# A change to a kernel

A Trainium2 kernel in raw Bass. Each change is traced through the code before it is run; then its result is given, and at the end why.

## The inputs

From the reference program:

~~~python
D_MODEL = 1024
BATCH = 1
SEQ = 256
DEPTH = 1
HEAD_DIM = 64
NSA_HEADS = 8
NSA_GROUPS = 2
NSA_REP = NSA_HEADS // NSA_GROUPS
CMP_BLOCK = 32
CMP_STRIDE = 16
CMP_HIDDEN = 256
SEL_BLOCK = 64
SEL_TOPK = 16
NSA_WINDOW = 512
NSA_QBLOCK = 128
SWA_HEADS = 8
SWA_KV_HEADS = 2
SWA_REP = SWA_HEADS // SWA_KV_HEADS
SWA_WINDOW = 128
SWA_QBLOCK = 128
D_FF = 4 * D_MODEL
NUM_BUCKETS = 32
MAX_DISTANCE = 1024
N_BIAS_HEADS = NSA_HEADS + SWA_HEADS
RMS_EPS = 1e-6
NSA_Q_DIM = NSA_HEADS * HEAD_DIM
NSA_KV_DIM = NSA_GROUPS * HEAD_DIM
SWA_Q_DIM = SWA_HEADS * HEAD_DIM
SWA_KV_DIM = SWA_KV_HEADS * HEAD_DIM
IN_SIZES = (NSA_Q_DIM,) + (NSA_KV_DIM,) * 6 + (3 * NSA_HEADS, SWA_Q_DIM, SWA_KV_DIM, SWA_KV_DIM, D_MODEL, D_MODEL)
IN_DIM = int(sum(IN_SIZES))
IN_OFFSETS = tuple(int(o) for o in np.cumsum(IN_SIZES)[:-1])
EPS = 1e-6
POOL_WINDOWS = (2, 4, 8, 16)
POOL_GROUPS = 4
POOL_WIDTH = D_MODEL // 2
POOL_GROUP_DIM = POOL_WIDTH // POOL_GROUPS
DN_HEADS = 8
CONV_WIDTH = 4
def setup_inputs(seed=0):
    out = dict(first_inputs(seed))
    for name, value in second_inputs(seed + 1).items():
        if name != "x":
            out[name + "_2"] = value
    return out
def setup_inputs(seed=0):
    import zlib
    import numpy as np
    out = dict(_drawn_inputs(seed))
    spreads = {}
    factors = {'attn_sinks': 6.288, 'dn_norm_w_2': 4.043, 'ffn_norm_w_2': 2.957}
    for name, (base, spread) in spreads.items():
        noise = np.random.default_rng([zlib.crc32(name.encode()), seed]).standard_normal(out[name].shape)
        drawn = base * np.exp(spread * noise) if base else spread * noise
        out[name] = jnp.asarray(drawn.astype(out[name].dtype))
    for name, factor in factors.items():
        out[name] = (out[name] * factor).astype(out[name].dtype)
    return out
~~~

## The kernel

This version passes the check below. Parts that the changes do not touch are left out, as marked.

~~~python
import concourse.bass as bass
from concourse import mybir
from contextlib import ExitStack
T = 256
D = 1024
UNITS = 457
class Sem:
    def __init__(self, handle):
        self.handle = handle
        self.value = 0
    def add(self, n):
        self.value += n
# ... lines 13 to 29 left out
    def do(self, fn, after=(), signal=True):
# ... lines 31 to 69 left out
def program(nc, I, out, tap=None):
# ... lines 71 to 79 left out
    with ctx:
# ... lines 81 to 85 left out
        big = sb("big", [128, 32768], F32)
# ... lines 87 to 278 left out
        def scaled_by(stat, name):
            def spread():
                tok[name] = stat.into(RSB)
            return {"hooks": {1: stat.sums, 4: spread}, "at": 4}
# ... lines 283 to 300 left out
        class Stat:
# ... lines 302 to 338 left out
            def spread(self):
                b = banks[self.bank]
                for tile in range(2):
                    t = pe.mm(b[:, T + 128 * tile:T + 128 * tile + 128],
                              RS2[:, 2 + tile:3 + tile].broadcast_to([128, 128]), ident[:, :], True, True, self.t,
                              tok["ident"], signal=True)
                return b[:, T:2 * T], t
            def into(self, dst, *after):
                rs, t = self.spread()
                a = act.act(dst, rs, AF.Copy, t, *after)
                idle[self.bank] = [a]
                return a
        tok = {}
        A = Arena(0, 32768)
        H = A.take(2048, T)
        RSA, RSB, RTMP, ACC = A.take(T), A.take(T), A.take(T), A.take(T)
        SQ4 = big[:, A.at - T:A.at + 3 * T].rearrange("p (a b) -> p a b", b=T)
        SQ = A.take(SQN * T, T)
        TMP = A.take(1024, T)
        BASE = A.at
        def unscaled(c, gain, ok, *free):
            g = gain[:, c:c + 1]
            h = act.act(XH[:, c, :], H[:, c, :], AF.Copy, ok, c_ready, *free, scale=g)
            l = dve.stt(XL[:, c, :], H[:, c, :], g, XH[:, c, :].bitcast(F32), ALU.mult, ALU.subtract, h, *free)
            return [h, l]
        def scaled_side(gain, rs_name, name, free, last=None, pace=1):
            got = tok[name] = {}
            m = {}
            free = list(free)
            while rs_name not in tok:
                yield
            for c in range(9):
                while c == 8 and last and not tok.get(last):
                    yield
                if c < 8:
                    m[c] = dve.stt(TMP[:, c % 2, :], H[:, c, :], gain[:, c:c + 1], RSB, ALU.mult, ALU.mult,
                                   tok[rs_name], got.get(c - 2))
                if c:
                    got[c - 1] = split_into(GH[:, c - 1, :], GL[:, c - 1, :], TMP[:, (c - 1) % 2, :], m[c - 1], *free,
                                            tok.get(last))
                for _ in range(pace):
                    yield
            tok[name + "_all"] = True
        s_x = [sem(f"x{i}") for i in range(4)]
        x_ok = []
        for i in range(4):
            x_ok += [sp.dma(H[:, 2 * i:2 * i + 2, :], I["xT"][:, 2 * i:2 * i + 2, :], s_x[i])] * 2
            if i < 2:
                st.fetch(i + 1)
        tok["ident"] = sp.dma(ident[:, :], I["ident"], s_ident)
        QN_QS = A.take(2048, T)
        QN, QS = QN_QS[:, 0:4, :], QN_QS[:, 4:8, :]
        KS, KW, KK = A.take(T), A.take(T), A.take(T)
        V = A.take(2 * 384, 384)
        GT = A.take(48, 24)
        SA, SB = A.take(2048, T), A.take(2048, T)
        BT = A.take(4096, T)
        KC2, VC2 = A.take(2 * 258, 258), A.take(2 * 258, 258)
        CX, CV = A.take(480, 30), A.take(480, 30)
        W1K, W1V = A.take(4096, 256), A.take(4096, 256)
        MIS = A.take(1560)
        s_l1 = sem("l1")
        POS = MIS[:, 0:32]
        W2K = MIS[:, 32:288].rearrange("p (a b) -> p a b", b=128)
        W2V = MIS[:, 288:416].rearrange("p (a b) -> p a b", b=64)
        RELB = MIS[0:32, 416:432]
        ONEH = MIS[0:32, 432:816]
        BMASK = MIS[0:16, 816:1200]
        SINK = MIS[:, 1200:1208]
        CM = MIS[:, 1208:1268].rearrange("p (a b) -> p a b", b=30)
        SEL = MIS[0:30, 1268:1396]
        HID = MIS[:, 1396:1516].rearrange("p (a b) -> p a b", b=30)
        KCT = MIS[:, 1516:1548]
        s_bias = sem("bias")
        for a, b in ((RELB, I["relb"]), (ONEH, I["oneh"]), (BMASK, I["bmask"])):
            bias_ok = sp.dma(a, b, s_bias)
        s_w1k, s_w1v = ([sem(f"{x}{j}") for j in range(4)] for x in ("w1k", "w1v"))
        Z = W1K.rearrange("p a b -> p (a b)")
        BDV = Z[:, 0:512].rearrange("p (a b) -> p a b", b=64)
        OA = Z[:, 512:1536].rearrange("p (t a b) -> p t a b", t=2, b=64)
        OB = Z[:, 1536:2560].rearrange("p (t a b) -> p t a b", t=2, b=64)
        TMPO = Z[:, 2560:3072].rearrange("p (a b) -> p a b", b=64)
        VCS = Z[0:30, 3072:3136]
# ... lines 422 to 428 stand in the diff
        Z = A.take(512)
        ST = Z[:, 0:128].rearrange("p (t a b) -> p t a b", t=2, b=8)
        NM = Z[:, 128:192].rearrange("p (a b) -> p a b", b=8)
        SUM = Z[:, 192:256].rearrange("p (a b) -> p a b", b=8)
        GS = Z[:, 256:304].rearrange("p (a b) -> p a b", b=24)
        NS = Z[:, 304:312]
        HRS = Z[:, 328:330]
        W8 = Z[:, 312:328].rearrange("p (a b) -> p a b", b=8)
        Z = A.take(256)
        SC = Z.rearrange("p (t a b) -> p t a b", t=2, b=16)
        pad_ok = [dve.memset(SC[:, :, :, 15:16], 0.0), dve.memset(KCT, 0.0)]
        stat = Stat(7, 8, ring=[SQ[:, i, :] for i in range(3)] + [TMP[:, i, :] for i in range(4)])
        X = {}
        for c in range(8):
            X[c] = unscaled(c, COL["mix_pre"], x_ok[c])
            if c == 1:
                st.split(1)
            if c == 3:
                st.split(2)
                st.fetch(4)
                for a, b in ((POS, I["pos"]), (W2K, I["w2k"]), (W2V, I["w2v"]), (SINK, I["sinks"]), (CM, I["cmask"]),
                             (SEL, I["sel"])):
                    l1_ok = sp.dma(a, b, s_l1)
        st.split(3)
        for c in range(8):
            stat.add(H[:, c, :], x_ok[c])
        def bias_side():
            VB = flat(QS)[0:16, 0:384]
            b, free = take_bank(6)
            t = pe.mm(b[0:16, 0:384], RELB, ONEH, True, True, free, bias_ok, signal=True)
            t = dve.tt(VB, b[0:16, 0:384], BMASK, ALU.add, t, bias_ok)
            idle[6] = [t]
            s_w, s_r = sem("toep_w"), sem("toep_r")
            scr = nc.dram_tensor("toeplitz", [16, 16, 384], F32).ap()
            t = sp.dma(scr, VB[:, None, :].broadcast_to([16, 16, 384]), s_w, t)
            tok["vb"] = t
            for a in range(8):
                yield
                src = bass.AP(scr.tensor, 127 - 16 * a, [[383, 16], [6144, 16], [1, 256]])
                r = sp.dma(BT[16 * a:16 * a + 16, :, :], src, s_r, t)
            tok["bt"] = r
            for which, w, src, s in (("w1k", W1K, I["w1k"], s_w1k), ("w1v", W1V, I["w1v"], s_w1v)):
                for j in range(4):
                    yield
                    tok[which, j] = sp.dma(w[:, 4 * j:4 * j + 4, :], src[:, 4 * j:4 * j + 4, :], s[j])
                    yield
        def ev_kc(dst, name):
            def f(ps, t):
                a = dve.tt(dst[0:64, 0, 1:257], ps[0:64, :], RSB[0:64, :], ALU.mult, t, tok["rs1"])
                b = dve.tt(dst[64:128, 1, 0:256], ps[64:128, :], RSB[64:128, :], ALU.mult, t)
                s = sem("sw_" + name)
                sp.dma(dst[64:128, 0, 0:256], dst[0:64, 0, 1:257], s, a)
                d = sp.dma(dst[0:64, 1, 1:257], dst[64:128, 1, 0:256], s, b)
                tok[name] = [b, d]
                return b
            return f
        def ev_scale(dst, name, *after):
            def f(ps, t):
                tok[name] = dve.tt(dst, ps, RSB, ALU.mult, t, [tok[a] for a in after])
                return tok[name]
            return f
        def ev_act(dst, name, func, *after, **kw):
            def f(ps, t):
                tok[name] = act.act(dst, ps, func, t, *after, **kw)
                return tok[name]
            return f
        def compress_side():
            while "vc" not in tok:
                yield
            yield
            for src, dst, col, name in ((KC2, CX, 0, "kc"), (VC2, CV, 16, "vc")):
                v = src[:, :, 1:257].rearrange("p g (n j two) -> p g j n two", j=8, two=2)
                o = dst.rearrange("p j (g n) -> p g j n", n=15)
                for half in range(2):
                    p = POS[:, col + 8 * half:col + 8 * half + 8]
                    for g in range(2):
                        ready = dve.tt(o[:, g, 8 * half:8 * half + 8, :], v[:, g, :, half:half + 15, 0],
                                       p[:, :, None].broadcast_to([128, 8, 15]), ALU.add, tok[name], l1_ok)
                tok["x" + name] = ready
            yield
# ... lines 509 to 617 left out
        def a_bias(s):
            tile, kind, c, g, heads, q, k, v, n, run = geometry(s)
            b = banks[3 + s % 2]
            for i, h in enumerate(heads):
                init = NS[:, h:h + 1] if kind == 2 else 3e38
                t = dve.do(lambda e, o=S[s % NS_][:, i, 0:n], i0=b[:, T * i:T * i + n],
                           i1=BT[:, (8 if kind == 2 else 0) + h, T - n:T], init=init, nm=NM[:, run, h:h + 1]:
                           e.tensor_tensor_reduce(o, i0, i1, -0.125, init, ALU.add, ALU.min, nm),
                           [exps[s], tok["bt"], freed.get(s - NS_), tok["ns"] if kind == 2 else None])
            idle[3 + s % 2] = [t]
            exps[s] = t
        def a_exp(s):
            tile, kind, c, g, heads, q, k, v, n, run = geometry(s)
            for i, h in enumerate(heads):
                x = S[s % NS_][:, i, 0:n]
                t = act.act(x, x, AF.Exp, exps[s], scale=-1.0, bias=NM[:, run, h:h + 1], accum_out=SUM[:, run, h:h + 1])
            exps[s] = t
        def a_transpose(s):
            tile, kind, c, g, heads, q, k, v, n, run = geometry(s)
            i = (5, 2)[s % 2]
            b, free = take_bank(i)
            for m in range(2 * (tile + 1)):
                t = pe.tr(b[:, 128 * m:128 * m + 128], S[s % NS_][:, m // (tile + 1), 128 * (m % (tile + 1)):
                                                                 128 * (m % (tile + 1)) + 128],
                          ident[:, :], free, exps[s], tok["ident"], signal=m == 2 * tile + 1)
            freed[s] = t
            pts[s] = t
        def a_evac(s):
            tile = steps[s][0]
            i = (5, 2)[s % 2]
            w = 256 * (tile + 1)
            t = act.act(PTS[s % NP_][:, 0:w], banks[i][:, 0:w], AF.Copy, pts[s], pv.get(s - NP_), tok["w1"])
            idle[i] = [t]
            pts[s] = t
        def a_values(s):
            tile, kind, c, g, heads, q, k, v, n, run = geometry(s)
            nb = tile + 1
            i = 6 + run % 2
            free = None
            if c == 0:
                _, free = take_bank(i)
            for m, h in enumerate(heads):
                for j in range(nb):
                    t = pe.mm(banks[i][:, 64 * h:64 * h + 64], PTS[s % NP_][:, (m * nb + j) * 128:(m * nb + j) * 128 + 128],
                              V[:, j, v:v + 64], j == 0, j == nb - 1, free, pts[s], tok["v"],
                              signal=m == 1 and j == nb - 1)
            pv[s] = t
        def a_finish(s):
            tile, kind, c, g, heads, q, k, v, n, run = geometry(s)
            if c < 3:
                return
            i = 6 + run % 2
            r = ST[:, tile, 4 + kind, :]
            if kind == 2:
                e = dve.tt(W8[:, tile, :], NM[:, run, :], NS, ALU.subtract, exps[s])
                e = act.act(W8[:, tile, :], W8[:, tile, :], AF.Exp, e)
                e = dve.tt(SUM[:, run, :], SUM[:, run, :], W8[:, tile, :], ALU.add, e)
                e = dve.recip(r, SUM[:, run, :], e)
            else:
                e = dve.recip(r, SUM[:, run, :], exps[s])
                e = dve.tt(r, r, GS[:, tile, 8 + 8 * kind:16 + 8 * kind], ALU.mult, e, tok["gs"])
            o = banks[i][:, :].rearrange("p (a b) -> p a b", b=64)
            sc = r[:, :, None].broadcast_to([128, 8, 64])
            if kind == 2:
                o_ok[1] = dve.tt(OB[:, tile, :, :], o, sc, ALU.mult, pv[s], e)
                idle[i] = [o_ok[1]]
            else:
                t = dve.tt(TMPO, o, sc, ALU.mult, pv[s], e, o_ok[0])
                idle[i] = [t]
                o_ok[0] = dve.tt(OA[:, tile, :, :], OA[:, tile, :, :], TMPO, ALU.add, t)
                if kind == 0:
                    return
            later(1, lambda: to_features((OA, OB)[kind // 2], 4 * (kind // 2), tile, o_ok[kind // 2], i))
        up_in = {}
        def to_features(src, chunk0, tile, ok, i):
            b, free = take_bank(i)
            for c in range(4):
                t = pe.tr(b[:, 128 * c:128 * c + 128], src[:, tile, 2 * c:2 * c + 2, :].rearrange("p a b -> p (a b)"),
                          ident[:, :], free, ok, signal=c == 3)
            ps = b[:, :].rearrange("p (a b) -> p a b", b=128)
            ts = slice(128 * tile, 128 * tile + 128)
            r = split_into(GH[:, chunk0:chunk0 + 4, ts], GL[:, chunk0:chunk0 + 4, ts], ps, t)
            idle[i] = list(r)
            for c in range(4):
                up_in.setdefault(chunk0 + c, []).extend(r)
        turn_list = []
        s = 0
        while s < len(steps):
            m = 2 if steps[s][0] == 0 else 1
# ... lines 707 to 713 stand in the diff
            n = len(turn_list)
            for turn in range(n + len(stages) - 1):
                while (turn >= 3 and "v" not in tok) or (turn >= 5 and "oc" not in tok) or (turn >= 12 and "qs3" not in tok):
                    yield
                for ks in spread:
                    for k in ks:
                        if 0 <= turn - k < n:
                            for s in turn_list[turn - k]:
                                stages[k][0](s)
                    yield
            tok["attn"] = True
        mains[:] = [[0, 1, 2, 3], 0]
        turns[0] = 4
        sides.append(bias_side())
        tiles([ev_kc(KC2, "kc"), ev_kc(VC2, "vc"), ev_scale(KS, "ks", "rs1"), ev_scale(KW, "kw", "rs1")]
              + [ev_scale(QN[:, c, :], f"qn{c}", "rs1") for c in range(2)], xs, X, stat=stat, name="rs1")
        sides.append(compress_side())
        sides.append(compressed_side())
        for c in range(2, 4):
            tile(ev_scale(QN[:, c, :], f"qn{c}", "rs1"), xs, X)
        sides.append(attention_side())
        st.share = 448
        mains[:] = [[0, 1], 1]
        i0, i1 = 2, 0
        (b0, f0), (b1, f1) = take_bank(i0), take_bank(i1)
        half_rs = dve.ts(HRS, RS2[:, 2:4], 0.5, None, ALU.mult, None, stat.t)
        for u in range(4):
            def parts(u=u):
                v, wh, wl, h_ok, l_ok = st.take()
                for kk in range(2):
                    k = 2 * u + kk
                    w = slice(512 * kk, 512 * kk + 512)
                    for b, f, ts in ((b0, f0, slice(0, 128)), (b1, f1, slice(128, 256))):
                        pe.mm(b[:, :], XH[:, k, ts], wh[:, w], k == 0, False, f if u == 0 else None, h_ok, X[k])
                        pe.mm(b[:, :], XL[:, k, ts], wh[:, w], False, False)
                        t = pe.mm(b[:, :], XH[:, k, ts], wl[:, w], False, k == 7, l_ok, signal=kk == 1)
                        yield
                st.done[v] = tok["tm"] = t
            def ev(u=u):
                if u < 3:
                    return
                r = []
                for tile, (b, i) in enumerate(((b0, i0), (b1, i1))):
                    r += [act.act(V[:, tile, :], b[:, 0:384], AF.Copy, tok["tm"], stat.t, scale=RS2[:, 2 + tile:3 + tile]),
                          act.act(GT[:, tile, :], b[:, 384:408], AF.Tanh, tok["tm"], half_rs,
                                  scale=HRS[:, tile:tile + 1])]
                    idle[i] = r[-2:]
                tok["gs"] = dve.ts(GS, GT, 1.0, 0.5, ALU.add, ALU.mult, r)
                tok["v"] = r
            unit(parts(), ev)
        def ev_gate(dst, name):
            def f(ps, t):
                r = dve.tt(dst, ps, RSB, ALU.mult, t)
                def tanh():
                    tok[name] = act.act(dst, dst, AF.Tanh, r, scale=0.5)
                later(1, tanh)
                return r
            return f
        tile(ev_scale(KK, "kk", "rs1"), xs, X)
        for c in range(4):
            tile(ev_scale(QS[:, c, :], f"qs{c}", "rs1", "vb"), xs, X)
        for c in range(8):
            tile(ev_gate(SA[:, c, :], f"ga{c}"), xs, X)
        for c in range(8):
            tile(ev_gate(SB[:, c, :], f"gb{c}"), xs, X)
        flush()
        tok["x_read"] = st.done[st.v]
        Y = QN_QS
        YB = [flat(TMP[:, 2 * n:2 * n + 2, :]) for n in range(2)]
        y_ok, merged = {}, {}
        def up_tile(i, chunk0, evac):
            bi = main_bank()
            b, free = take_bank(bi)
            end = {}
            def ev():
                idle[bi] = [evac(i, b, end["t"])]
            unit(products([b[:, 0:T], b[:, T:2 * T]], free, gs, up_in, nk=4, k0=chunk0, end=end), ev)
        def up_a(i, b, t):
            g = flat(SA[:, 2 * i:2 * i + 2, :])
            merged[i] = dve.stt(g, g, 1.0, b[:, :], ALU.add, ALU.mult, t, [tok[f"ga{c}"] for c in (2 * i, 2 * i + 1)])
# ... lines 794 to 834 left out
        def turn(y, gain, gain_next, x_free, soon_=True, scale=None):
# ... lines 836 to 839 left out
            rs, t = stat.spread()
# ... lines 841 to 1954 left out
~~~

## The check

Each version is built for the chip and then run in the instruction-level simulator with its race detector on. The run must end, and the outputs must be finite and agree with the reference within bounds. A version can fail by a data race, a semaphore race, a deadlock, NaN or inf, wrong values, a read of memory that it has not written, or a refusal by the build. The simulator fills memory that was never written with NaN and refuses most reads of bytes that still belong to an earlier tile.

## Change 1, to the kernel above

~~~diff
--- before.py
+++ after.py
@@ -422,7 +422,7 @@
         HTM = Z[0:30, 512:1024]
         PCT = [Z[:, 3136 + 128 * i:3264 + 128 * i] for i in range(2)]
         Z = W1V.rearrange("p a b -> p (a b)")
-        NS_ = 4
+        NS_ = 6
         S = [A.take(512, T) for i in range(NS_)]
         NP_ = 4
         PTS = [Z[:, 512 * i:512 * i + 512] for i in range(NP_)]
@@ -707,7 +707,7 @@
             turn_list.append(list(range(s, s + m)))
             s += m
         stages = [[a_scores], [a_bias], [a_exp], [a_transpose], [a_evac], [a_values], [a_finish]]
-        spread = ((4, 5), (2, 3), (1,), (6, 0))
+        spread = ((1, 4), (5,), (2, 3), (6, 0))
         def attention_side():
             while "qn3" not in tok or "kw" not in tok or "bt" not in tok:
                 yield
~~~

### Trace

1. Hunk one sets `NS_` from 4 to 6. It lengthens list `S` (each entry `A.take(512, T)` inside `big`), moves the `ST`/`NM`/`SUM` block and `SC` up, and changes `S[s % NS_]` and `freed.get(s - NS_)`. Hunk two changes issue order in a turn from stages 4,5 | 2,3 | 1 | 6,0 to 1,4 | 5 | 2,3 | 6,0. It touches banks 3/4 (scores), 5/2 (transposes), 6/7 (values), plus `S` and `PTS`.

2. Space. `big` has 32768 floats and does not grow. Takes: H 2048, four T 1024, TMP 1024, QN_QS 2048, KS/KW/KK 768, V 768, GT 48, SA/SB 4096, BT 4096, KC2/VC2 1032, CX/CV 960, W1K/W1V 8192, MIS 1560, S 6*512 = 3072, then 512 and 256. The sum is 31504 floats, plus `SQN*256`. `SQN` is defined in left-out lines. The ring uses three SQ rows and `SQ4` spans ACC plus three rows, which fits SQN = 3: 768 more, 32272 floats = 129088 bytes against 131072. SQN = 4 gives 32528, still inside. Takes in the omitted lines cannot be added.

3. Turns. The `m` rule puts two tile-0 steps in a turn and one tile-1 step. With four steps per run (`c` 0..3), the gate `turn >= 12` with `qs3` fits kinds 0 and 1 occupying 4 + 8 turns before kind 2. The step list itself is left out. Turn t runs stage k on `turn_list[t-k]`.

4. Is `freed.get(s - NS_)` filled when bias is issued? Bias in turn t now precedes the turn's transpose, so transposes issued reach `turn_list[t-4]`. Unfreed are t-1, t-2 and t-3, at most 2+2+2 = 6 steps. Turn 1 writes slots 0,1; turn 2 slots 2,3; turn 3 slots 4,5. In turn 4, steps 6,7 want `freed[0]`, `freed[1]`, set by the turn-3 transposes if these are two-step turns; they are tile 0. Under step 3's layout, turn 13 biases steps 16,17 and wants 10,11, transposed in turns 9 and 10. The last step, 21 (runs of 4 giving 16+2+2+... ), needs recounting in the next step.

5. Correction: six runs of four give 24 steps, 0 to 23. Kind 2 tile 0 holds 16..19 in turns 12,13, and tile 1 holds 20..23 in turns 14..17. Step 23 is biased in turn 18 and wants `freed[17]`, transposed in turn 15. Every lookup hits. With four slots the new order would have missed; with six it does not.

6. Are the other per-step tokens present? Scores(t-1) were issued at the end of turn t-1, before bias in turn t. Exp works on t-2, biased in the previous turn. Transpose on t-3 has its exp from turn t-1; evac on t-4 has `pts` from turn t-1; values on t-5 have their evac. `tok["bt"]` is gated before turn 0. Evac keeps its place in the first group, so `tok["w1"]` is sought after as many yields as before. `tok["ns"]` is first sought in turn 13, some yields earlier; its producer is left out.

7. Banks. Scores(t) take banks 3/4 after bias(t-1), whose DVE token is in `idle`; order 1 before 0 holds. Transpose(t-3) takes 5/2 after evac(t-4), since 4 still precedes 3. The Trainium skill's PSUM page makes any two engines on one bank and quadrant collide, so these `idle` waits matter; each is set before the take.

8. `PTS` has four slots. Evac of t-4 needs values of t-6, issued last turn; at most t-4 and t-5 are live, four steps. Closed.

9. Banks 6/7 and the deferred `to_features`. Run 0 finishes in turn 7 and run 2's first values come in turn 9; run 3 finishes in turn 17 and run 5's values come in turn 19. Stage 5 moved one group later, so the deferred transposes have one more yield before the bank is taken again. `NM` and `SUM` have eight run rows for six runs.

10. Can a queue cycle arise? Each wait visible here names an instruction already issued, so in-order queues progress. `S[4]`, `S[5]` are written by bias across `0:n`, then exp and transpose read written columns.

11. Weighing. The riskiest access is the bias write to a reused `S` slot ahead of the turn's transposes, closed by `freed.get(s - NS_)` with six slots. Residual risk lies in unseen takes and later-phase buffers over the shifted region. The forecast is a pass.

Verdict before the run: it passes the check (chance of passing: 83 in 100).

### Result

The version passed the check.

## Why change 1 passed

A near version failed with a data race:

~~~text
RaceCondition: Single-core race (core 0)
WRITE(big) without proper synchronization with prior op READ(big) which is PE instruction #318, but this WRITE is only synchronized with PE instructions through #295.
Prior Instruction I-2670 :  PE Matmult out=[dt.float32@bank5_set:[[512, 128], [1, 128]]] in=[dt.float32@ident_set:[[128, 128], [1, 128]], dt.float32@big_set+28432:[[32768, 128], [1, 128]]] start_tensor_calc=True stop_tensor_calc=True is_transpose=True tile_size=(128, 128) tile_position=(0, 0) 
[cut]
~~~

From that version to this one:

~~~diff
--- before.py
+++ after.py
@@ -423,5 +423,5 @@
         PCT = [Z[:, 3136 + 128 * i:3264 + 128 * i] for i in range(2)]
         Z = W1V.rearrange("p a b -> p (a b)")
-        NS_ = 4
+        NS_ = 6
         S = [A.take(512, T) for i in range(NS_)]
         NP_ = 4
~~~

The place most likely to break is reuse of an `S` slot. The new `spread` issues `a_bias` in a turn's first group and `a_transpose` in the third, so the transposes issued so far reach only `turn_list[t-4]`. `a_bias` guards its write with `freed.get(s - NS_)`, and a missing key gives None, so no wait.

With `NS_ = 4` and two-step turns, turn 3 biases steps 4 and 5 into slots 0 and 1 while `freed[0]` and `freed[1]` are still unset. With `NS_ = 6`, turn 3 uses slots 4 and 5. Turn 4 reuses slots 0 and 1, if its turn also holds two steps, after turn 3 has set their tokens. At most three turns of two steps are unfreed, which is six slots. The old `spread` issued transposes before bias, so four slots were enough there.

The near version's message fits: a PE transpose reads `big_set+28432`. The printed takes up to `S` sum to 27664 floats without `SQ`; three SQ rows add 768, giving 28432, the start of `S[0]`. The unsynchronized WRITE is likely the `a_bias` output to that slot; the message does not name it. The deciding rule comes from the code: the token must exist when the wait is built.

On a chip. No chip run of this version is shown, and a pass in the simulator leaves that open.

The trace in hindsight. The forecast was right. Step 4 decided it: six possible unfreed steps against six slots, and step 5 states that four slots would have missed.

Step 4's "The last step, 21" is false: six runs of four end at step 23, as step 5 corrects. The other recounts hold, including 31504 floats without `SQ`, 32272 with three rows, and 129088 bytes.

The message's 28432 supports three SQ rows, which step 2 could only infer from the ring. The pass settles, for the simulator, the doubts over left-out takes, the earlier use of `tok["ns"]` and the later phases. The run layout in steps 3, 5 and 9 rested on the unprinted step list.

To carry over. When a pipeline's stages are reordered and a reuse wait is looked up with `.get(s - N)`, count the steps whose freeing stage has not yet been issued at the lookup. N must be at least that many, since a missing key silently removes the wait.
